# A change to a kernel

A Trainium2 kernel in Tile for eight cores. Each change is traced through the code before it is run; then its result is given, and at the end why.

## The inputs

From the reference program:

~~~python
D_MODEL = 1024
BATCH = 1
SEQ = 512
DEPTH = 1
CHUNK = 64
D_MIX = D_MODEL
D_RWKV = D_MIX // 2
D_CONV = D_MIX - D_RWKV
HEAD_SIZE = 64
N_HEADS = D_RWKV // HEAD_SIZE
LORA_W = 64
LORA_A = 64
LORA_G = 128
CONV_WIDTH = 31
D_FF = 2816
D_SHIFT = 3 * D_RWKV + LORA_W + LORA_A + LORA_G
D_IN = D_SHIFT + 2 * D_CONV
RMS_EPS = 1e-6
GN_EPS = 64e-5
LN_EPS = 1e-5
DECAY_SCALE = math.exp(-0.5)
kernel_name = "hybrid_rwkv7_conformer_conv_macaron_block"
_first_inputs = setup_float32
_narrow_inputs = setup_float32
~~~

The reference program's inputs, by name, type and shape, before any split over the cores:

~~~text
x: bfloat16 [1, 512, 1024]
ffn1_norm_pre: bfloat16 [1, 1024]
ffn1_norm_post: bfloat16 [1, 1024]
ffn1_w_gu: bfloat16 [1, 1024, 5632]
ffn1_w_down: bfloat16 [1, 2816, 1024]
mix_norm_pre: bfloat16 [1, 1024]
mix_norm_post: bfloat16 [1, 1024]
w_in: bfloat16 [1, 1024, 2816]
shift_mu: bfloat16 [1, 1792]
w_up: bfloat16 [1, 64, 512]
w0: bfloat16 [1, 512]
a_up: bfloat16 [1, 64, 512]
a0: bfloat16 [1, 512]
g_up: bfloat16 [1, 128, 512]
k_k: bfloat16 [1, 512]
k_a: bfloat16 [1, 512]
r_k: bfloat16 [1, 8, 64]
gn_w: bfloat16 [1, 512]
gn_b: bfloat16 [1, 512]
conv_dw: bfloat16 [1, 31, 512]
conv_b: bfloat16 [1, 512]
conv_ln_w: bfloat16 [1, 512]
conv_ln_b: bfloat16 [1, 512]
w_out: bfloat16 [1, 1024, 1024]
ffn2_norm_pre: bfloat16 [1, 1024]
ffn2_norm_post: bfloat16 [1, 1024]
ffn2_w_gu: bfloat16 [1, 1024, 5632]
ffn2_w_down: bfloat16 [1, 2816, 1024]
~~~

## The kernel

This version passes the check below.

~~~python
import math
import numpy as np
import ml_dtypes
from concourse import mybir, bass, libnrt
BF = mybir.dt.bfloat16
F32 = mybir.dt.float32
A = mybir.AluOpType
AF = mybir.ActivationFunctionType
G = [list(range(8))]
RMS_EPS = 1e-6
GN_EPS = 64e-5
LN_EPS = 1e-5
DECAY = math.exp(-0.5)
DFF = 2816
FS = DFF // 8
MT = (128, 128, 96)
def input_shard_spec():
    return {}
def _consts():
    i = np.arange(128)
    s, t = i[:, None], i[None, :]
    ident = (s == t).astype(np.float32)
    blk = (s // 32) == (t // 32)
    md = (blk & (s > t)).astype(np.float32)
    mdT = (blk & (s < t)).astype(np.float32)
    blk64 = (s // 64 == t // 64).astype(np.float32)
    cen = ident - blk64 / 64
    su = (s < t).astype(np.float32)
    iu = (s <= t).astype(np.float32)
    ones = np.ones((128, 128), np.float32)
    hb = np.zeros((128, 2), np.float32)
    hb[:64, 0] = 1
    hb[64:, 1] = 1
    stk32 = (s % 32 == t[:, :32]).astype(np.float32)
    stk64 = (s % 64 == t[:, :64]).astype(np.float32)
    return ident.astype(ml_dtypes.bfloat16), np.concatenate([md, mdT, blk64, cen, su, iu, ones, hb, blk, stk32, stk64], 1).astype(ml_dtypes.bfloat16)
def kernel(tc, ins, outs):
    nc = tc.nc
    sb = tc.sbuf_pool(name="sb", bufs=1)
    wk = tc.sbuf_pool(name="wk", bufs=2)
    pp = tc.psum_pool(name="pp", bufs=8)
    with sb as sb, wk as wk, pp as pp:
        _body(tc, nc, ins, outs, sb, wk, pp)
def _body(tc, nc, ins, outs, sb, wk, pp):
    V, S, PE, GP, SY = nc.vector, nc.scalar, nc.tensor, nc.gpsimd, nc.sync
    def ps(shape=(128, 512), dt=F32):
        return pp.tile(list(shape), dt, name="ps", tag="ps")
    def send(cc, i, out_ap, in_ap, **kw):
        inc = cc.remote_dma_broadcast_einops(out_ap, in_ap, remote_sem=cc.sems[i], **kw)
        cc.wait_inc(cc.sems[i], inc, acquire=[out_ap])
    def coll(out_ap, in_ap, stream, **kw):
        with tc.collective(replica_groups=G, shared_outs=[out_ap], sems=1, stream=stream) as cc:
            send(cc, 0, out_ap, in_ap, **kw)
    E = mybir.EngineType
    ALL = {E.PE, E.Activation, E.DVE, E.Pool, E.SP}
    region = tc.manual_schedule(engines=ALL)
    region.__enter__()
    warm = sb.tile([128, 512], BF, name="warm")
    V.memset(warm[:], 0.0)
    mh = sb.tile([128, 4], F32, name="mh")
    V.memset(mh[:], -0.5)
    epsv = sb.tile([128, 3], F32, name="epsv")
    V.memset(epsv[:], 0.0)
    V.memset(epsv[:, 0:1], RMS_EPS)
    pre = sb.tile([128, 1], F32, name="pre")
    S.activation(pre[:], epsv[:, 0:1], AF.Sqrt, bias=epsv[:, 0:1])
    x = ins["x"][0]
    xt = sb.tile([128, 4, 1024], BF, name="xt", tag="hT", bufs=2)
    xv = x.rearrange("(t p) d -> p t d", p=128)
    tab_i, tab_c = _consts()
    ident_t = sb.tile([128, 128], BF, name="ident")
    for t in range(4):
        SY.dma_start(out=xt[:, t, :], in_=xv[:, t, :])
        if t == 0:
            SY.dma_start(out=ident_t[:], in_=nc.inline_tensor(tab_i, name="ident_tab")[:, :])
    pid = SY.partition_id()
    pidg = GP.partition_id()
    pidp = PE.partition_id()
    tile, par = pidp // 2, pidp % 2 * 64
    prmB = sb.tile([16, 128], BF, name="prmB")
    GP.dma_start(out=prmB[0:8, :], in_=ins["ffn1_norm_pre"][0].rearrange("(k p) -> k p", p=128))
    cst = sb.tile([128, 8 * 128 + 98], BF, name="cst")
    ident = ident_t[:]
    md, mdT, blk64, cen = (cst[:, 128 * i:128 * (i + 1)] for i in range(4))
    suiu = cst[:, 512:768]
    ones = cst[:, 768:896]
    hb = cst[:, 896:898]
    blk, stk32, stk64 = cst[:, 898:1026], cst[:, 1026:1058], cst[:, 1058:1122]
    pairm = sb.tile([128, 128], F32, name="pairm")
    pa_ = sb.tile([128, 128], F32, name="pairh")
    smu = ins["shift_mu"]
    prmC = sb.tile([10, 128], BF, name="prmC")
    consts = [lambda: S.dma_start(out=prmC[0:1, :], in_=smu[0:1, 1664:1792]),
              lambda: S.dma_start(out=prmC[1:5, :], in_=ins["conv_ln_w"][0].rearrange("(j n) -> j n", j=4)),
              lambda: S.dma_start(out=prmC[9:10, :], in_=smu[0:1, 1536:1664]),
              lambda: S.dma_start(out=prmC[5:9, :], in_=ins["conv_ln_b"][0].rearrange("(j n) -> j n", j=4))]
    wgu = [sb.tile([128, 8, 2, FS], BF, name="wgu0", tag="wgu")]
    wd = [sb.tile([128, 3, 8, 1024], BF, name="wd0", tag="wd")]
    def loads_gu(w, dst):
        wv = w[0].rearrange("(k p) (g n) -> p k g n", p=128, g=2)
        return [lambda k=k, g=g: SY.dma_start(out=dst[:, k:k + 2, g, :],
                                              in_=wv[:, k:k + 2, g, bass.ds(pid * FS, FS)])
                for g in range(2) for k in range(0, 8, 2)]
    def loads_d(w, dst):
        wv = w[0].rearrange("(r x) n -> x r n", r=8)
        return [lambda m=m, r=r: SY.dma_start(out=dst[:MT[m], m, r, :], in_=wv[m * 128:m * 128 + MT[m], r, :])
                for m in range(3) for r in range(8)]
    prm = sb.tile([9, 128], BF, name="prm")
    prmD = sb.tile([16, 128], BF, name="prmD")
    V.memset(prmD[:], 0.0)
    c0 = slice(0, 64)
    small = [lambda: GP.dma_start(out=prm[0:3, c0],
                                  in_=smu[0][0:1536].rearrange("(j n) -> j n", j=3)[:, bass.ds(pidg * 64, 64)])]
    for row, nm in ((3, "w0"), (4, "a0"), (5, "k_k"), (6, "k_a"), (8, "conv_b")):
        small.append(lambda row=row, nm=nm: GP.dma_start(out=prm[row:row + 1, c0],
                                                         in_=ins[nm][:, bass.ds(pidg * 64, 64)]))
    small.append(lambda: GP.dma_start(out=prm[7:8, c0], in_=ins["r_k"][0][bass.ds(pidg, 1), :]))
    gains = {}
    def bc_gain(nm):
        t = sb.tile([128, 512], BF, name="g_" + nm)
        gains[nm] = t
        def go():
            return [SY.dma_start(out=t[64 * h:64 * h + 64, :],
                                 in_=ins[nm][0:1, 512 * h:512 * h + 512].to_broadcast([64, 512])) for h in range(2)]
        return go
    xs = sb.tile([128, 512], BF, name="xs")
    wup = sb.tile([128, 64], BF, name="wup")
    aup = sb.tile([128, 64], BF, name="aup")
    gup = sb.tile([128, 64], BF, name="gup")
    gnw = sb.tile([128, 64], BF, name="gnw")
    gnb = sb.tile([128, 64], BF, name="gnb")
    cdw = ins["conv_dw"][0][:, bass.ds(pidg * 64, 64)]
    small += [lambda: GP.dma_start(out=prmD[0:15, :].rearrange("j (w c) -> j w c", w=2),
                                   in_=cdw[0:30, :].rearrange("(j w) c -> j w c", w=2)),
              lambda: GP.dma_start(out=prmD[15:16, 0:64], in_=cdw[30:31, :])]
    grow = sb.tile([1, 2, 1024], BF, name="grow")
    orow = sb.tile([1, 64], BF, name="orow")
    V.memset(orow[:], 1.0)
    early = [lambda: SY.dma_start(out=grow[:, 0, :], in_=ins["ffn1_norm_post"][:, :]),
             lambda: SY.dma_start(out=grow[:, 1, :], in_=ins["mix_norm_pre"][:, :])]
    for nm in ("ffn1_norm_post", "mix_norm_pre"):
        gains[nm] = sb.tile([128, 512], BF, name="g_" + nm)
    ups = [lambda t=t, nm=nm, h=h: GP.dma_start(out=t[64 * h:64 * h + 64, :],
                                                   in_=ins[nm][0][:, bass.ds(pidg * 64, 64)])
              for t, nm in ((wup, "w_up"), (aup, "a_up")) for h in range(2)] + [
              lambda: GP.dma_start(out=gup[:], in_=ins["g_up"][0][:, bass.ds(pidg * 64, 64)])]
    for f in loads_gu(ins["ffn1_w_gu"], wgu[0]):
        f()
    for i, f in enumerate(loads_d(ins["ffn1_w_down"], wd[0])):
        f()
        if i >= 4 and early:
            early.pop(0)()
    SY.dma_start(out=cst[:], in_=nc.inline_tensor(tab_c, name="cst_tab")[:, :])
    wiv = ins["w_in"][0].rearrange("(k p) n -> p k n", p=128)
    wl = sb.tile([128, 8, 256], BF, name="wl")
    wp = sb.tile([128, 5, 8, 64], BF, name="wp")
    for k in range(0, 8, 4):
        SY.dma_start(out=wl[:, k:k + 4], in_=wiv[:, k:k + 4, 1536:1792])
    for j, base in enumerate((512, 0, 1024, 1792, 2304)):
        SY.dma_start(out=wp[:, j], in_=wiv[:, :, bass.ds(pid * 64 + base, 64)])
    wo = ins["w_out"][0]
    woa = sb.tile([128, 4, 1024], BF, name="woa")
    wob = sb.tile([128, 4, 1024], BF, name="wob")
    late = [lambda: SY.dma_start(out=gnw[:], in_=ins["gn_w"][:, bass.ds(pid * 64, 64)].to_broadcast([128, 64])),
            lambda: SY.dma_start(out=gnb[:], in_=ins["gn_b"][:, bass.ds(pid * 64, 64)].to_broadcast([128, 64]))]
    late += [lambda d=d: SY.dma_start(out=wob[:, 2 * d:2 * d + 2], in_=wo[512 + 256 * d:768 + 256 * d, :].rearrange(
        "(k p) n -> p k n", p=128)) for d in range(2)]
    late += [lambda d=d: SY.dma_start(out=woa[64 * d:64 * d + 64], in_=wo[256 * d:256 * d + 256, :].rearrange(
        "(r p) n -> p r n", p=64)) for d in range(2)]
    late += [bc_gain(nm) for nm in ("mix_norm_post", "ffn2_norm_pre", "ffn2_norm_post")]
    wgu.append(sb.tile([128, 8, 2, FS], BF, name="wgu1", tag="wgu"))
    wd.append(sb.tile([128, 3, 8, 1024], BF, name="wd1", tag="wd"))
    late += loads_gu(ins["ffn2_w_gu"], wgu[1]) + loads_d(ins["ffn2_w_down"], wd[1])
    def dep(inst, after):
        tc.add_manual_dep(inst.ins, after.ins.name, mybir.DependencyInfo(
            mybir.DependencyClass.Sync, mybir.DependencyReason.DATA), reason="order")
    def late_loads(n, after):
        for f in late[:n]:
            d = f()
            for i in d if isinstance(d, list) else [d]:
                dep(i, after)
        del late[:n]
    def rsqrt(src, add, n=1, op=A.add, dt=F32):
        p = src.shape[0]
        b = wk.tile([128, 4], dt, name="rs_b" + str(dt)[-4:])
        a = wk.tile([128, 4], F32, name="rs_a")
        V.tensor_scalar(a[:p, 0:n], src, add, None, op)
        GP.tensor_tensor(b[:p, 0:n], a[:p, 0:n], mh[:p, 0:n], A.pow)
        return b
    def warm_pe(n):
        p = ps()
        for _ in range(n):
            PE.matmul(p[:], warm[:, 0:128], warm[:], start=True, stop=True)
    warm_pe(8)
    g1T = sb.tile([128, 8], F32, name="g1T")
    xT = sb.tile([128, 8, 512], BF, name="xT", tag="hT", bufs=2)
    pt0 = ps((128, 1024), BF)
    ssx = []
    def square(t):
        ss = wk.tile([128, 1], F32, name=f"ss{t}", bufs=1)
        sq = wk.tile([128, 1024], BF, name="sq", tag="j2", bufs=4)
        if t == 1:
            V.tensor_tensor_reduce(sq[:], xt[:, t, :], xt[:, t, :], 1.0, 0.0, A.mult, A.add, ss[:])
        else:
            S.activation(sq[:], xt[:, t, :], AF.Square, accum_out=ss[:])
        ssx.append(ss)
    dgx, px = [None] * 4, {}
    def scale(t):
        sd = wk.tile([128, 1], F32, name=f"ms{t}", bufs=1)
        S.activation(sd[:], ssx[t][:], AF.Sqrt, scale=1.0 / 1024, bias=epsv[:, 0:1])
        r = wk.tile([128, 1], F32, name=f"r{t}", bufs=1)
        dgx[t] = (wk.tile([128, 128], BF, name=f"dgx{t}", bufs=1), r, sd)
    def flip(t):
        V.reciprocal(dgx[t][1][:], dgx[t][2][:])
        V.tensor_scalar(dgx[t][0][:], ident, dgx[t][1][:], None, A.mult)
        for q in range(2):
            px[t, q] = ps((128, 4, 128))
            for k in range(4):
                kk = 4 * q + k
                PE.matmul(px[t, q][:, k, :], xt[:, t, kk * 128:(kk + 1) * 128], dgx[t][0][:], start=True, stop=True)
    def evac_x(t, how):
        for q in range(2):
            if how[q] == "v":
                V.tensor_tensor(xT[:, 4 * q:4 * q + 4, t * 128:(t + 1) * 128], px[t, q][:],
                                g1T[:, 4 * q:4 * q + 4].unsqueeze(2).to_broadcast([128, 4, 128]), A.mult)
            else:
                for k in range(4):
                    S.activation(xT[:, 4 * q + k, t * 128:(t + 1) * 128], px[t, q][:, k, :], AF.Copy,
                                 scale=g1T[:, 4 * q + k:4 * q + k + 1])
    def start_x():
        square(0)
        square(1)
        scale(0)
        scale(1)
        square(2)
        scale(2)
        flip(0)
        PE.transpose(pt0[:, 0:8], prmB[0:8, :], ident[0:8, 0:8])
        flip(1)
        V.tensor_copy(g1T[:], pt0[:, 0:8])
        for f in small:
            f()
        warm_pe(3)
        evac_x(0, "vs")
        evac_x(1, "vv")
        square(3)
        scale(3)
    KS = (0, 1, 4, 5, 2, 3, 6, 7)
    def mm_acc(acc, lhsT, rhs, start, stop):
        for j in range(2):
            for h in range(2):
                mm = PE.matmul(acc[j][64 * h:64 * h + 64, 0:256], lhsT, rhs(512 * h + 256 * j),
                               start=start, stop=stop, tile_position=(0, 64 * h))
        return mm
    gate0 = {}
    def ffn(i, rhs, hook=None):
        recv = [sb.tile([128, 8, 64], BF, name=f"rc{i}_{m}", tag=f"rc{m}") for m in range(3)]
        with tc.collective(replica_groups=G, shared_outs=[rc[:] for rc in recv], sems=3, stream=f"ffn{i}") as cc:
            for m in range(3):
                ms = MT[m]
                g, u = ps(), ps()
                for half in range(2) if i == 0 and m == 0 else ():
                    for j, o in enumerate((g, u)):
                        for k in range(8):
                            PE.matmul(o[:, 256 * half:256 * half + 256], wgu[0][:, k, j, 0:128],
                                      xT[:, k, 256 * half:256 * half + 256], start=k == 0, stop=k == 7)
                        if half == 0 and j == 0:
                            flip(2)
                            flip(3)
                            evac_x(2, "vs")
                            evac_x(3, "vv")
                            S.activation(pre[:], epsv[:, 0:1], AF.Silu)
                            for f in consts:
                                f()
                first = i == 0 and m == 0
                for o, j, ks in () if first else ((g, 0, KS[0:4]), (u, 1, KS[0:4]), (g, 0, KS[4:]), (u, 1, KS[4:])):
                    for k in ks:
                        mm = PE.matmul(o[:ms, :], wgu[i][:, k, j, m * 128:m * 128 + ms], rhs(k),
                                       start=k == KS[0], stop=k == KS[-1])
                        gate0.setdefault(i, mm)
                sg = wk.tile([128, 512], BF, name="sg")
                S.activation(sg[:ms, :], g[:ms, :], AF.Silu)
                at = wk.tile([128, 512], BF, name="at", bufs=3)
                V.tensor_tensor(at[:ms, :], sg[:ms, :], u[:ms, :], A.mult)
                send(cc, m, recv[m][:ms], at[:ms, :].rearrange("p (s f) -> p s f", s=8),
                     rearrange="R p S f -> S p R f")
                if hook is not None:
                    hook(m)
        S.activation(pre[:], epsv[:, 0:1], AF.Sqrt, bias=epsv[:, 0:1])
        acc = (ps(), ps())
        for m in range(3):
            ms = MT[m]
            if hook is not None and m == 2:
                hook(3)
            for r in range(8):
                mm_acc(acc, recv[m][:ms, r, :], lambda lo: wd[i][:ms, m, r, lo:lo + 256],
                       m == 0 and r == 0, m == 2 and r == 7)
            if hook is not None and m == 2:
                hook(4)
        return acc
    def big(dt=F32):
        return wk.tile([128, 512], dt, name="big", tag="j2", bufs=4)
    sqj = sb.tile([128, 512], BF, name="sqj")
    sqk2 = sb.tile([128, 512], BF, name="sqk2")
    def stats(acc, xin, gpost, n, gpre=None):
        s4 = wk.tile([128, 4], F32, name="s4")
        if xin is xs:
            GP.tensor_tensor(ximg[:], xs[:], gm[:], A.mult)
        u = big()
        for j in range(2):
            o = slice(256 * j, 256 * j + 256)
            S.activation(sqj[:, o], acc[j][:, 0:256], AF.Square, accum_out=s4[:, j:j + 1])
            o = slice(256 - 256 * j, 512 - 256 * j)
            V.tensor_tensor(u[:, o], acc[1 - j][:, 0:256], gpost[:, o], A.mult)
        if n == 3:
            if pqx:
                V.tensor_scalar(c00[:], pqx.pop()[:, 0:1], RMS_EPS, None, A.add)
            S.activation(sqj[:], u[:], AF.Square, accum_out=s4[:, 3:4])
            V.tensor_tensor_reduce(sqk2[:], u[:], xin[:], 2.0, 0.0, A.mult, A.add, s4[:, 2:3])
        GP.tensor_tensor(s4[:, 1:2], s4[:, 0:1], s4[:, 1:2], A.add)
        pq = ps()
        PE.matmul(pq[:, 0:n], pairm[:], s4[:, 1:n + 1], start=True, stop=True)
        ug = None
        if n == 3:
            ug = big()
            V.tensor_tensor(ug[:], u[:], gpre, A.mult)
        c = wk.tile([128, 1], F32, name="sd")
        S.activation(c[:], pq[:, 0:1], AF.Sqrt, bias=epsv[:, 0:1])
        c3 = wk.tile([128, 3], F32, name="c3")
        if n == 3:
            V.tensor_copy(c3[:], pq[:, 0:3])
        a = wk.tile([128, 1], F32, name="pa")
        V.reciprocal(a[:], c[:])
        return u, c3, a, ug
    def resid_norm(acc, xin, c0, gpost, ximg, gpre, xout, name):
        hT = sb.tile([128, 2, 8, 256], BF, name=name, tag="hT", bufs=2)
        lo_ = name == "h1"
        with tc.collective(replica_groups=G, shared_outs=[hT[:, 0], hT[:, 1]] + ([la[:]] if lo_ else []),
                           sems=2 + lo_, stream=name) as cc:
            ss = resid_norm_body(cc, hT, acc, xin, c0, gpost, ximg, gpre, xout, name)
        def at_k(k, rs=slice(0, 8)):
            o = 64 * (2 * (k // 4) + k % 2)
            return hT[:, (k % 4) // 2, rs, o:o + 64]
        return at_k, ss
    def resid_norm_body(cc, hT, acc, xin, c0, gpost, ximg, gpre, xout, name):
        u, c3, a, ug = stats(acc, xin, gpost, 3, gpre)
        warm_pe(5)
        t = wk.tile([128, 1], F32, name="tq")
        V.scalar_tensor_tensor(t[:], c3[:, 2:3], a[:], c3[:, 1:2], A.mult, A.add)
        ss = sb.tile([128, 1], F32, name="ss_" + name)
        V.scalar_tensor_tensor(ss[:], t[:], a[:], c0[:], A.mult, A.add)
        sd2 = wk.tile([128, 1], F32, name="sd2")
        S.activation(sd2[:], ss[:], AF.Sqrt)
        if name == "h1":
            S.activation(pre[:], epsv[:, 0:1], AF.Exp)
        h = wk.tile([128, 512], BF, name="hn")
        r2 = wk.tile([128, 1], F32, name="rr2")
        dr = wk.tile([128, 128], BF, name="dgx")
        for j in range(2):
            o = slice(256 * j, 256 * j + 256)
            V.scalar_tensor_tensor(h[:, o], ug[:, o], a[:], ximg[:, o], A.mult, A.add)
            if j == 0:
                V.reciprocal(r2[:], sd2[:])
                V.tensor_scalar(dr[:], ident, r2[:], None, A.mult)
        hs = [wk.tile([128, 2, 2, 64], BF, name=f"hs{i}") for i in range(2)]
        for i, e in enumerate((V.tensor_copy, S.copy)):
            pt = ps((128, 2, 128))
            for j in range(2):
                q = 2 * i + j
                PE.matmul(pt[:, j, :], h[:, q * 128:(q + 1) * 128], dr[:], start=True, stop=True)
            e(hs[i][:], pt[:].rearrange("p q (h t) -> p h q t", h=2))
            send(cc, i, hT[:, i], hs[i][:].rearrange("p h q t -> p (h q t)"), repeat="R p f -> S p R f")
        if name == "h1":
            lora(cc, hs)
        else:
            S.activation(pre[:], epsv[:, 0:1], AF.Silu)
        V.scalar_tensor_tensor(xout[:], u[:], a[:], xin[:], A.mult, A.add)
        if name == "h1":
            V.tensor_scalar(rkb[:], hb, prmT[:, 7:8], None, A.mult)
            V.tensor_tensor(dwd[:], stk64.unsqueeze(1).to_broadcast([128, 16, 64]),
                            dwT[:].unsqueeze(2).to_broadcast([128, 16, 64]), A.mult)
        warm_pe(3 if name == "h1" else 6)
        return ss
    def lora(cc, hs):
        for j, col in ((0, 9), (1, 11)):
            pl = ps()
            for k in KS:
                PE.matmul(pl[:, 0:64], wl[:, k, 128 * j:128 * j + 128], hs[k % 4 // 2][:, k // 4, k % 2, :],
                          start=k == KS[0], stop=k == KS[-1])
            S.activation(ql[:, j, 1:65], pl[:, 0:64], AF.Copy, scale=prmT[:, col:col + 1])
            V.scalar_tensor_tensor(lo[:, j, 0:64], pl[:, 0:64], omu[:, col:col + 1], ql[:, j, 0:64], A.mult, A.add)
        V.tensor_copy(lo[:, :, 64:65], ql[:, :, 64:65])
        S.activation(lo[0:64, 0, 1:64], lo[0:64, 0, 1:64], AF.Tanh)
        S.activation(lo[:, 1, 1:64], lo[:, 1, 1:64], AF.Tanh)
        send(cc, 2, la[:], lo[:], repeat="R p j t -> S p R j t")
    dwT = sb.tile([128, 16], BF, name="dwT")
    prmT = sb.tile([128, 20], F32, name="prmT")
    omu = sb.tile([128, 12], F32, name="omu")
    hw = sb.tile([128, 6], F32, name="hw")
    dwd = sb.tile([128, 16, 64], BF, name="dwd")
    rkb = sb.tile([128, 2], BF, name="rkb")
    sx0 = sb.tile([128, 1], F32, name="sx0")
    mixed = (1, 0, 2)
    qh = sb.tile([128, 3, 257], F32, name="qh")
    V.memset(qh[0:64, :, 0:1], 0.0)
    ql = sb.tile([128, 2, 65], F32, name="ql")
    V.memset(ql[:, :, 0:1], 0.0)
    lo = sb.tile([128, 2, 66], BF, name="lo")
    V.memset(lo[:, :, 65:66], 0.0)
    la = sb.tile([128, 8, 2, 66], BF, name="la")
    pmc = sb.tile([128, 2], F32, name="pmc")
    V.memset(pmc[:, 0:1], 0.5 * DECAY)
    V.memset(pmc[:, 1:2], -0.5 * DECAY)
    N32 = sb.tile([128, 4, 128], BF, name="N32")
    N64 = sb.tile([128, 4, 128], BF, name="N64")
    GP.memset(N32[:], 0.0)
    GP.memset(N64[:], 0.0)
    cs = sb.tile([128, 2, 288], BF, name="cs")
    V.memset(cs[:, 0, 0:30], 0.0)
    V.memset(cs[64:128, :, 285:288], 0.0)
    rcv = sb.tile([64, 8, 64], BF, name="rcv")
    ra = sb.tile([128, 8, 64], BF, name="ra")
    pqx = []
    def prep(m):
        if m == 0:
            for h in range(2):
                p = ps()
                PE.matmul(p[0:64, :], ident[:, bass.ds(par, 64)],
                          xt[:, bass.ds(tile, 1), 512 * h:512 * h + 512].squeeze(1), start=True, stop=True)
                V.tensor_copy(xs[64 * h:64 * h + 64, :], p[0:64, :])
            GP.tensor_scalar(pa_[:], ident, 1.0 / 1024, None, A.mult)
            for h in range(2):
                o, q = slice(64 * h, 64 * h + 64), slice(64 - 64 * h, 128 - 64 * h)
                GP.tensor_scalar(pairm[:, o], ident[:, q], 1.0 / 1024, None, A.mult)
                GP.tensor_tensor(pairm[:, o], pairm[:, o], pa_[:, o], A.add)
        if m == 1:
            for g, t in enumerate((gp1, gm)):
                p = ps()
                for h in range(2):
                    PE.matmul(p[64 * h:64 * h + 64, :], orow[:], grow[:, g, 512 * h:512 * h + 512],
                              start=True, stop=True, tile_position=(0, 64 * h))
                S.activation(t[:], p[:], AF.Copy, scale=0.5 if g == 0 else 1.0)
        if m == 0:
            V.tensor_copy(prm[:, 64:128], prm[:, 0:64])
        if m == 2:
            for f in ups:
                f()
            pt = ps((128, 1024), BF)
            PE.transpose(pt[:, 0:16], prmD[:, :], ident[0:16, 0:16])
            PE.transpose(pt[:, 32:41], prm[:, :], ident[0:9, 0:9])
            PE.transpose(pt[:, 44:54], prmC[:], ident[0:10, 0:10])
            V.tensor_scalar(dwT[:], pt[:, 0:16], 0.5, None, A.mult)
            V.tensor_copy(prmT[:, 0:9], pt[:, 32:41])
            V.tensor_copy(prmT[:, 9:10], pt[:, 53:54])
            V.tensor_scalar(prmT[:, 11:12], pt[:, 44:45], 0.5, None, A.mult)
            V.tensor_scalar(prmT[:, 12:20], pt[:, 45:53], 0.5, None, A.mult)
            V.tensor_scalar(omu[:, 0:10], prmT[:, 0:10], -1.0, 1.0, A.mult, A.add)
            V.tensor_scalar(omu[:, 11:12], prmT[:, 11:12], -1.0, 0.5, A.mult, A.add)
            V.tensor_scalar(hw[:, 4:5], prmT[:, 5:6], 0.5, None, A.mult)
            V.tensor_scalar(hw[:, 5:6], prmT[:, 5:6], -1.0, None, A.mult)
            V.tensor_scalar(hw[:, 0:2], prmT[:, 3:5], 0.5, None, A.mult)
            V.tensor_scalar(hw[:, 2:3], prmT[:, 6:7], 0.5, None, A.mult)
            V.tensor_scalar(hw[:, 3:4], prmT[:, 6:7], -0.5, 1.0, A.mult, A.add)
        if m == 3:
            jx = big(BF)
            V.tensor_tensor_reduce(jx[:], xs[:], xs[:], 1.0, 0.0, A.mult, A.add, sx0[:])
        if m == 4:
            pqx.append(ps())
            PE.matmul(pqx[0][:, 0:1], pairm[:], sx0[:], start=True, stop=True)
    gp1, gm = gains["ffn1_norm_post"], gains["mix_norm_pre"]
    ximg = sb.tile([128, 512], F32, name="ximg")
    c00 = sb.tile([128, 1], F32, name="c00")
    start_x()
    acc = ffn(0, lambda k: xT[:, k, :], prep)
    x1 = sb.tile([128, 512], F32, name="x1")
    h1, ss1 = resid_norm(acc, xs, c00, gp1[:], ximg, gm[:], x1, "h1")
    def proj_half(w, p=None, ks=range(8)):
        if p is None:
            p = ps()
        for n in ks:
            k = KS[n]
            for h in range(2):
                mm = PE.matmul(p[64 * h:64 * h + 64, 0:256], w(k), h1(k, slice(4 * h, 4 * h + 4)),
                               start=n == 0, stop=n == 7, tile_position=(0, 64 * h))
                first.append(mm)
        return p
    first = []
    def mix_q(p, row):
        S.activation(qh[:, mixed.index(row), 1:257], p[:, 0:256], AF.Copy, scale=prmT[:, row:row + 1])
    def mix_v(p, row, out):
        q = qh[:, mixed.index(row), :]
        V.tensor_copy(q[64:128, 0:1], q[0:64, 256:257])
        V.scalar_tensor_tensor(out[:], p[:, 0:256], omu[:, row:row + 1], q[:, 0:256], A.mult, A.add)
    def f32t(name):
        return sb.tile([128, 256], F32, name=name, tag="t1", bufs=9)
    def v2(t):
        return t[:].rearrange("p (c t) -> p c t", c=2)
    def b2(m):
        return m.unsqueeze(1).to_broadcast([128, 2, 128])
    def b4(m):
        return m.unsqueeze(1).to_broadcast([128, 4, 128])
    mixc = tc.collective(replica_groups=G, shared_outs=[rcv[:], ra[:]], sems=2, stream="mix")
    cm = mixc.__enter__()
    pk = proj_half(lambda k: wp[:, 0, k, :], ks=range(4))
    late_loads(22, first[0])
    pr = proj_half(lambda k: wp[:, 1, k, :], ks=range(4))
    proj_half(lambda k: wp[:, 0, k, :], pk, range(4, 8))
    mix_q(pk, 1)
    kx = f32t("kx")
    V.tensor_tensor(la[:, 1:8, :, 0:1], la[:, 1:8, :, 0:1], la[:, 0:7, :, 64:65], A.add)
    S.activation(la[0:64, :, 0, 0:1], la[0:64, :, 0, 0:1], AF.Tanh)
    S.activation(la[:, :, 1, 0:1], la[:, :, 1, 0:1], AF.Tanh)
    pd, pa = ps(), ps()
    for o, p, up in ((0, pd, wup), (64, pa, aup)):
        for h in range(2):
            PE.matmul(p[64 * h:64 * h + 64, 0:256], up[o:o + 64, :], la[o:o + 64, 4 * h:4 * h + 4, 0, 0:64],
                      start=True, stop=True, tile_position=(o, 64 * h))
    proj_half(lambda k: wp[:, 1, k, :], pr, range(4, 8))
    mix_v(pk, 1, kx)
    thd = f32t("thd")
    S.activation(thd[:], pd[:, 0:256], AF.Tanh, scale=0.5, bias=hw[:, 0:1])
    sqk = sb.tile([128, 256], BF, name="sqk")
    S.activation(sqk[:], kx[:], AF.Square, scale=prmT[:, 5:6])
    tha = f32t("tha")
    S.activation(tha[:], pa[:, 0:256], AF.Tanh, scale=0.5, bias=hw[:, 1:2])
    cum = sb.tile([128, 257], F32, name="cum")
    V.memset(cum[:, 0:1], 0.0)
    Ep = sb.tile([128, 2, 129], F32, name="Ep")
    Em = sb.tile([128, 2, 129], F32, name="Em")
    bpm = sb.tile([128, 4], F32, name="bpm")
    pcp, pss = ps(), ps()
    pca, pcg, pbc = pcp, pcp[:, 256:512], pss[:, 256:512]
    knb = sb.tile([128, 4], BF, name="knb")
    def kn2_path():
        proj_half(lambda k: wp[:, 3, k, :], pca, range(4))
        for c in range(2):
            PE.matmul(pss[:, 2 * c:2 * c + 2], sqk[:, c * 128:(c + 1) * 128], hb, start=True, stop=True)
        proj_half(lambda k: wp[:, 3, k, :], pca, range(4, 8))
        kn2 = sb.tile([128, 4], F32, name="kn2")
        V.tensor_scalar(kn2[:], pss[:, 0:4], 1e-12, None, A.max)
        return kn2
    for c in range(2):
        V.tensor_tensor_scan(cum[:, 128 * c + 1:128 * c + 129], ones, thd[:, c * 128:(c + 1) * 128],
                             cum[:, 128 * c:128 * c + 1], A.add, A.add)
        V.tensor_scalar(bpm[:, 2 * c:2 * c + 2], pmc[:], cum[:, 128 * c + 64:128 * c + 65], None, A.mult)
        for e, sg in ((Ep, -0.5), (Em, 0.5)):
            S.activation(e[:, c, :], cum[:, 128 * c:128 * c + 129], AF.Exp, scale=sg * DECAY,
                         bias=bpm[:, 2 * c + (e is Em):2 * c + (e is Em) + 1])
    kn2 = kn2_path()
    bb = f32t("bb")
    V.scalar_tensor_tensor(bb[:], tha[:], 1.0, kx[:], A.add, A.mult)
    with nc.allow_low_precision(reason="matmul operand"):
        V.reciprocal(knb[:], kn2[:])
    proj_half(lambda k: wp[:, 4, k, :], pcg, range(2))
    for c in range(2):
        for h in range(2):
            PE.matmul(pbc[64 * h:64 * h + 64, c * 128:(c + 1) * 128],
                      knb[:, 2 * c + h:2 * c + h + 1].to_broadcast([128, 64]), ident,
                      start=True, stop=True, tile_position=(0, 64 * h))
    proj_half(lambda k: wp[:, 4, k, :], pcg, range(2, 8))
    pv = proj_half(lambda k: wp[:, 2, k, :], ks=range(4))
    mix_q(pr, 0)
    thg = f32t("thg")
    S.activation(thg[:], pcg[:, 0:256], AF.Tanh, scale=0.5)
    ZR = sb.tile([128, 2, 2, 128], BF, name="ZR")
    BT = sb.tile([128, 2, 128], BF, name="BT")
    KT = sb.tile([128, 2, 128], BF, name="KT")
    V.scalar_tensor_tensor(bb[:], bb[:], hw[:, 4:5], pbc[:, 0:256], A.mult, A.mult)
    V.scalar_tensor_tensor(ZR[:, :, 0, :], v2(kx), hw[:, 5:6], Ep[:, :, 0:128], A.mult, A.mult)
    V.tensor_tensor(BT[:], v2(bb), Em[:, :, 1:129], A.mult)
    fac = f32t("fac")
    GP.tensor_scalar(fac[:], tha[:], hw[:, 2:3], hw[:, 3:4], A.mult, A.add)
    kp = f32t("kp")
    GP.tensor_tensor(kp[:], kx[:], fac[:], A.mult)
    GP.tensor_tensor(KT[:], v2(kp), Em[:, :, 1:129], A.mult)
    rkk = sb.tile([128, 256], BF, name="rkk")
    sx = sb.tile([128, 512], BF, name="sx")
    GP.tensor_copy(sx[:].rearrange("p (r t) -> p r t", r=8), la[:, :, 1, 0:64])
    Nd = sb.tile([128, 4, 128], BF, name="Nd")
    NdT = sb.tile([128, 4, 128], BF, name="NdT")
    Azk = sb.tile([128, 4, 128], BF, name="Azk")
    Arb = sb.tile([128, 4, 128], BF, name="Arb")
    Ark = sb.tile([128, 4, 128], BF, name="Ark")
    psN, psA = [], []
    def n_parts(h):
        g = slice(2 * h, 2 * h + 2)
        for o in (0, 64):
            S.copy(N32[o + 32:o + 64, g, o:o + 32], psN[h][o + 32:o + 64, :, o:o + 32])
        S.copy(N64[64:128, g, 0:64], psN[h][64:128, :, 0:64])
    for h in range(2):
        q = slice(64 * h, 64 * h + 64)
        psN.append(ps((128, 2, 128)))
        psA.append(ps((128, 2, 128)))
        for c in range(2):
            PE.matmul(psN[h][:, c, :], ZR[q, c, 0, :], BT[q, c, :], start=True, stop=True, tile_position=(64 * h, 0))
        for c in range(2):
            PE.matmul(psA[h][:, c, :], BT[q, c, :], ZR[q, c, 0, :], start=True, stop=True, tile_position=(64 * h, 0))
    proj_half(lambda k: wp[:, 2, k, :], pv, range(4, 8))
    for h in range(2):
        g = slice(2 * h, 2 * h + 2)
        V.tensor_tensor(Nd[:, g, :], psN[h][:], b2(md), A.mult)
        V.tensor_tensor(NdT[:, g, :], psA[h][:], b2(mdT), A.mult)
        if h == 0:
            n_parts(0)
    rx = f32t("rx")
    def gs(g):
        return slice(2 * g, 2 * g + 2)
    def mm2(lhsT, rhs, g, dst, eng, add=None):
        p = ps((128, 2, 128))
        for c in range(2):
            i = 2 * g + c
            PE.matmul(p[:, c, :], lhsT[:, i, :], rhs[:, i, :], start=True, stop=True)
        if add is not None:
            V.tensor_tensor(dst[:, gs(g), :], p[:], add[:, gs(g), :], A.add)
        elif eng == "v":
            V.tensor_copy(dst[:, gs(g), :], p[:])
        else:
            S.copy(dst[:, gs(g), :], p[:])
    def mt(name):
        return sb.tile([128, 4, 128], BF, name=name, tag="mm", bufs=10)
    Gc = [sb.tile([128, 4, 32], BF, name=f"Gc{k}", tag="Gc", bufs=2) for k in range(4)]
    def level(lev, P, PT, fill):
        P_, PT_ = mt(f"P{lev}"), mt(f"PT{lev}")
        for g in range(2):
            mm2(PT, P, g, P_, "s")
            if lev < 4:
                mm2(P, PT, g, PT_, "v")
            fill(g)
        pG = ps((128, 4, 32))
        for i in range(4):
            r = Gc[lev - 2][:, i, :] if lev > 1 else stk32
            PE.matmul(pG[:, i, :], ident, r, start=True, stop=False)
            PE.matmul(pG[:, i, :], P[:, i, :], r, start=False, stop=True)
        if lev == 4:
            V.tensor_copy(Gc[lev - 1][:], pG[:])
        else:
            S.copy(Gc[lev - 1][:], pG[:])
        fill(2)
        return P_, PT_
    pc, pcn = [None], [0]
    def conv_mm(n):
        if pc[0] is None:
            pc[0] = ps()
        for j in range(pcn[0], min(pcn[0] + n, 16)):
            for h in range(2):
                PE.matmul(pc[0][64 * h:64 * h + 64, 0:256], dwd[:, j, :], cs[:, h, 2 * j:2 * j + 256],
                          start=j == 0, stop=j == 15, tile_position=(0, 64 * h))
        pcn[0] += n
    vx = sb.tile([128, 256], BF, name="vx")
    su, iu = suiu[:, 0:128], suiu[:, 128:256]
    def amat(kind, h):
        q = slice(64 * h, 64 * h + 64)
        g = slice(2 * h, 2 * h + 2)
        p = ps((128, 2, 128))
        l, j, dst = {"zk": (KT, 0, Azk), "rb": (BT, 1, Arb), "rk": (KT, 1, Ark)}[kind]
        for c in range(2):
            PE.matmul(p[:, c, :], l[q, c, :], ZR[q, c, j, :], start=True, stop=True, tile_position=(64 * h, 0))
        S.copy(dst[:, g, :], p[:])
    def hc(ap):
        return ap.rearrange("p (c h j) -> p h c j", c=2, h=2)
    def ic(ap):
        return ap.rearrange("p (h c) j -> p h c j", h=2)
    X0 = sb.tile([128, 4, 128], BF, name="X0")
    nat = sb.tile([128, 4, 4, 64], BF, name="nat")
    Bn, Kn, Vn, Vc = nat[:, 0], nat[:, 1], nat[:, 2], nat[:, 3]
    def glu(h):
        o = 64 * h
        V.scalar_tensor_tensor(cs[o:o + 64, h, 30 - h:286 - h], thg[o:o + 64, :], 1.0, pca[o:o + 64, 0:256],
                               A.add, A.mult)
    gn = sb.tile([128, 4, 64], F32, name="gn")
    bon = sb.tile([128, 4], F32, name="bon")
    gw2 = sb.tile([128, 4, 64], F32, name="gw2")
    bv = sb.tile([128, 4, 64], F32, name="bv")
    bvb = sb.tile([128, 4, 64], BF, name="bvb")
    dlo = sb.tile([64, 8], F32, name="dlo")
    dd = sb.tile([64, 4], F32, name="dd")
    GP.tensor_copy(dlo[:, 0:2], Ep[64:128, :, 128])
    GP.tensor_copy(dlo[:, 2:4], Em[64:128, :, 0])
    GP.tensor_tensor(dd[:, 0:1], Ep[0:64, 0, 128:129], Em[0:64, 1, 0:1], A.mult)
    GP.tensor_tensor(dd[:, 1:2], Ep[0:64, 1, 128:129], dlo[:, 2:3], A.mult)
    GP.tensor_tensor(dd[:, 2:3], dlo[:, 0:1], dlo[:, 3:4], A.mult)
    def fill1(g):
        if g == 0:
            glu(0)
            GP.tensor_copy(cs[0:64, 1, 0:30], cs[0:64, 0, 256:286])
            GP.tensor_copy(cs[64:128, 1, 0:29], cs[0:64, 0, 257:286])
            GP.tensor_copy(cs[64:128, 0, 29:285], cs[0:64, 0, 30:286])
        elif g == 1:
            n_parts(1)
            glu(1)
            GP.tensor_copy(cs[0:64, 1, 30:286], cs[64:128, 1, 29:285])
        else:
            mix_q(pv, 2)
    def fill2(g):
        if g == 1:
            mix_v(pv, 2, vx)
        elif g == 2:
            amat("zk", 0)
            amat("zk", 1)
            GP.tensor_tensor(Azk[:], Azk[:], b4(su), A.mult)
    def fill3(g):
        if g == 1:
            conv_mm(3)
        elif g == 2:
            pv2 = ps()
            for c in range(2):
                PE.matmul(pv2[:, 128 * c:128 * c + 128], vx[:, c * 128:(c + 1) * 128], cen, start=True, stop=True)
                PE.matmul(pv2[:, 256 + 128 * c:384 + 128 * c], vx[:, c * 128:(c + 1) * 128], ident,
                          start=True, stop=True)
            V.tensor_copy(ic(Vc), hc(pv2[:, 0:256]))
            S.copy(ic(Vn), hc(pv2[:, 256:512]))
            mix_v(pr, 0, rx)
    def fill4(g):
        if g == 0:
            ptz = ps((128, 1024), BF)
            for c in range(2):
                PE.transpose(ptz[:, c * 128:c * 128 + 128], ZR[:, c, 0, :], ident)
            S.copy(ic(X0[:, :, 0:64]), hc(ptz[:, 0:256]))
        elif g == 2:
            pav = ps((128, 4, 64))
            for i in range(4):
                PE.matmul(pav[:, i, :], Azk[:, i, :], Vc[:, i, :], start=True, stop=True)
            S.copy(X0[:, :, 64:128], pav[:])
            GP.tensor_mul(rkk[:], rx[:], kp[:])
            conv_mm(4)
    P, PT = level(1, Nd, NdT, fill1)
    P, PT = level(2, P, PT, fill2)
    P, PT = level(3, P, PT, fill3)
    P, PT = level(4, P, PT, fill4)
    TT = mt("TT")
    for g in range(2):
        p = ps((128, 2, 32))
        for c in range(2):
            PE.matmul(p[:, c, :], ident, Gc[3][:, 2 * g + c, :], start=True, stop=False)
            PE.matmul(p[:, c, :], P[:, 2 * g + c, :], Gc[3][:, 2 * g + c, :], start=False, stop=True)
        V.tensor_tensor(TT[:, gs(g), :].rearrange("p i (b j) -> p i b j", b=4),
                        p[:].unsqueeze(2).to_broadcast([128, 2, 4, 32]),
                        blk.rearrange("p (b j) -> p b j", b=4).unsqueeze(1).to_broadcast([128, 2, 4, 32]), A.mult)
    ptk = ps((128, 1024), BF)
    for j, src in enumerate((BT, KT)):
        for c in range(2):
            o = j * 256 + c * 128
            PE.transpose(ptk[:, o:o + 128], src[:, c, :], ident)
    pg = ps((128, 4, 64))
    for i in range(4):
        PE.matmul(pg[:, i, :], ones, gup[:], start=True, stop=False)
        PE.matmul(pg[:, i, :], sx[:, i * 128:i * 128 + 128], gup[:], start=False, stop=True)
    pbn = ps()
    for c in range(2):
        PE.matmul(pbn[:, 2 * c:2 * c + 2], rkk[:, c * 128:(c + 1) * 128], rkb[:], start=True, stop=True)
    S.activation(gn[:], pg[:], AF.Copy, scale=0.5)
    S.copy(bon[:].rearrange("p (h c) -> p h c", h=2), pbn[:, 0:4].rearrange("p (c h) -> p h c", c=2))
    GP.tensor_tensor(gw2[:], gn[:], gnw[:].unsqueeze(1).to_broadcast([128, 4, 64]), A.mult)
    GP.tensor_tensor(bv[:], Vn, bon[:].unsqueeze(2).to_broadcast([128, 4, 64]), A.mult)
    GP.tensor_tensor(bv[:], bv[:], gnb[:].unsqueeze(1).to_broadcast([128, 4, 64]), A.add)
    GP.tensor_tensor(bvb[:], bv[:], gn[:], A.mult)
    for j in range(2):
        S.copy(ic(nat[:, j]), hc(ptk[:, 256 * j:256 * j + 256]))
    conv_mm(2)
    V.tensor_tensor(ZR[:, :, 1, :], v2(rx), Ep[:, :, 1:129], A.mult)
    Q32, X1, X2 = (mt(n) for n in ("Q32", "X1", "X2"))
    EE = sb.tile([128, 4, 64], BF, name="EE")
    Q64 = sb.tile([64, 4, 64], BF, name="Q64")
    for g in range(2):
        mm2(N32, TT, g, Q32, "s")
        mm2(TT, X0, g, X1, "v")
        p = ps((128, 2, 64))
        for c in range(2):
            PE.matmul(p[:, c, :], TT[:, 2 * g + c, :], N64[:, 2 * g + c, 0:64], start=True, stop=True)
        S.copy(EE[:, gs(g), :], p[:])
    amat("rb", 0)
    amat("rb", 1)
    GP.tensor_tensor(Arb[:], Arb[:], b4(iu), A.mult)
    conv_mm(3)
    for g in range(2):
        mm2(Q32, X1, g, X2, "v", add=X1)
        p = ps((128, 2, 64))
        for c in range(2):
            i = 2 * g + c
            PE.matmul(p[0:64, c, :], EE[:, i, :], ident[:, 64:128], start=True, stop=False)
            PE.matmul(p[0:64, c, :], EE[:, i, :], Q32[:, i, 64:128], start=False, stop=True)
        S.copy(Q64[:, gs(g), :], p[0:64])
    amat("rk", 0)
    amat("rk", 1)
    GP.tensor_tensor(Ark[:], Ark[:], b4(iu), A.mult)
    conv_mm(4)
    sc = sb.tile([64, 512], BF, name="sc")
    for h in range(2):
        S.activation(sc[:, 256 * h:256 * h + 256], pc[0][64 * h:64 * h + 64, 0:256], AF.Identity,
                     bias=prmT[64 * h:64 * h + 64, 8:9])
    send(cm, 0, rcv[:], sc[:].rearrange("p (s f) -> p s f", s=8), rearrange="R p S f -> S p R f")
    MTs = sb.tile([64, 4, 64], BF, name="MTs")
    RpT = sb.tile([64, 4, 128], BF, name="RpT")
    for g in range(2):
        p = ps((128, 2, 128))
        for c in range(2):
            i = 2 * g + c
            PE.matmul(p[64:128, c, :], Q64[:, i, :], X2[0:64, i, :], start=True, stop=True, tile_position=(0, 64))
        V.tensor_tensor(X2[64:128, gs(g), :], p[64:128], X2[64:128, gs(g), :], A.add)
    X3 = X2
    ST = sb.tile([64, 4, 64], BF, name="ST")
    ssy = sb.tile([128, 4], F32, name="ssy")
    rsy = sb.tile([128, 4], F32, name="rsy")
    ya = sb.tile([128, 4, 64], BF, name="ya")
    sa = sb.tile([128, 512], BF, name="sa")
    pu = [ps(), ps(), ps()]
    py = {}
    def u_part(i):
        PE.matmul(pu[i][0:64, 0:64], Bn[:, i, :], X3[:, i, 64:128], start=True, stop=False)
        PE.matmul(pu[i][0:64, 0:64], Kn[:, i, :], Vc[:, i, :], start=False, stop=i == 0)
    def st_step(i):
        if i > 0:
            PE.matmul(pu[i][0:64, 0:64], MTs[:, i, :], ST[:, i, :], start=False, stop=True)
        V.tensor_scalar(ST[:, i + 1, :], pu[i][0:64, 0:64], dd[:, i:i + 1], None, A.mult)
    def mr(g):
        pmt = ps((64, 2, 64))
        prt = ps((64, 2, 128))
        for c in range(2):
            i = 2 * g + c
            PE.matmul(pmt[:, c, :], ident[:, 0:64], ident[:, 0:64], start=True, stop=False)
            PE.matmul(pmt[:, c, :], X3[:, i, 0:64], Bn[:, i, :], start=False, stop=True)
        S.copy(MTs[:, gs(g), :], pmt[:])
        for c in range(2):
            i = 2 * g + c
            PE.matmul(prt[:, c, :], ident[:, 64 * g:64 * g + 64], ZR[:, c, 1, :], start=True, stop=False)
            PE.matmul(prt[:, c, :], X3[:, i, 0:64], Arb[:, i, :], start=False, stop=True)
        S.copy(RpT[:, gs(g), :], prt[:])
    def y_part(i):
        py[i] = ps()
        PE.matmul(py[i][:, 0:64], Ark[:, i, :], Vc[:, i, :], start=True, stop=False)
        PE.matmul(py[i][:, 0:64], Arb[:, i, :], X3[:, i, 64:128], start=False, stop=i == 0)
        if i > 0:
            PE.matmul(py[i][:, 0:64], RpT[:, i, :], ST[:, i, :], start=False, stop=True)
    def y_sq(i):
        jy = wk.tile([128, 64], BF, name="jy")
        S.activation(jy[:], py[i][:, 0:64], AF.Square, accum_out=ssy[:, i:i + 1])
    def y_rs(i, n):
        g = slice(i, i + n)
        GP.tensor_scalar(rsy[:, g], ssy[:, g], 1.0 / 64, GN_EPS, A.mult, A.add)
        GP.tensor_tensor(rsy[:, g], rsy[:, g], mh[:, 0:n], A.pow)
    def y_out(i):
        V.scalar_tensor_tensor(ya[:, i, :], py[i][:, 0:64], rsy[:, i:i + 1], gw2[:, i, :], A.mult, A.mult)
    def y_fin(i, copy):
        p = ps((128, 2, 128))
        for c in range(2):
            for j, t in enumerate((ya, bvb)):
                for o in (0, 64):
                    PE.matmul(p[o:o + 64, c, :], t[:, i + c, :], ident, start=j == 0, stop=j == 1,
                              tile_position=(0, o))
        copy(sa[:, i * 128:i * 128 + 256].rearrange("p (c t) -> p c t", c=2), p[:])
    u_part(0)
    st_step(0)
    mr(0)
    u_part(1)
    st_step(1)
    mr(1)
    u_part(2)
    y_part(0)
    y_sq(0)
    y_part(1)
    y_sq(1)
    st_step(2)
    y_rs(0, 2)
    y_part(2)
    y_sq(2)
    ptc = ps((128, 1024), BF)
    for r in range(8):
        lastc = PE.transpose(ptc[0:64, r * 64:(r + 1) * 64], rcv[:, r, :], ident[0:64, 0:64])
    late_loads(5, lastc)
    y_part(3)
    y_sq(3)
    lst = sb.tile([64, 6], F32, name="lst")
    lmv = sb.tile([64, 2], F32, name="lmv")
    V.bn_stats(lst[:], ptc[0:64, 0:512])
    V.bn_aggr(lmv[:], lst[:])
    lr = rsqrt(lmv[:, 1:2], LN_EPS)
    y_rs(2, 2)
    warm_pe(5)
    ln = sb.tile([64, 512], BF, name="ln")
    ob = sb.tile([128, 4, 64], BF, name="ob")
    y_out(0)
    y_out(1)
    V.tensor_scalar(ln[:], ptc[0:64, 0:512], lmv[:, 0:1], lr[0:64, 0:1], A.subtract, A.mult)
    y_fin(0, S.copy)
    lz = f32t("lz")
    pto = [ps((128, 1024), BF) for _ in range(2)]
    for q in (2, 3, 0, 1):
        PE.transpose(pto[q > 0][:, q * 64:(q + 1) * 64], ln[:, q * 128:(q + 1) * 128], ident[0:64, 0:64])
    warm_pe(1)
    y_out(2)
    y_out(3)
    for q in (2, 3, 1):
        S.activation(lz[:, q * 64:q * 64 + 64], pto[q > 0][:, q * 64:q * 64 + 64], AF.Identity,
                     scale=prmT[:, 12 + q:13 + q], bias=prmT[:, 16 + q:17 + q])
    V.tensor_scalar(lz[:, 0:64], pto[0][:, 0:64], prmT[:, 12:13], prmT[:, 16:17], A.mult, A.add)
    y_fin(2, V.tensor_copy)
    warm_pe(3)
    lth = f32t("lth")
    S.activation(lth[:], lz[:], AF.Tanh)
    V.scalar_tensor_tensor(ob[:].rearrange("p q t -> p (q t)"), lth[:], 1.0, lz[:], A.add, A.mult)
    send(cm, 1, ra[:], sa[:].rearrange("p (s f) -> p s f", s=8), rearrange="R p S f -> S p R f")
    mixc.__exit__(None, None, None)
    S.activation(pre[:], epsv[:, 0:1], AF.Sqrt, bias=epsv[:, 0:1])
    V.tensor_tensor(ximg[:], x1[:], gains["ffn2_norm_pre"][:], A.mult)
    V.tensor_scalar(gains["ffn2_norm_post"][:], gains["ffn2_norm_post"][:], 0.5, None, A.mult)
    accm = (ps(), ps())
    for q in range(4):
        mm_acc(accm, ob[:, q, :], lambda lo: wob[:, q, lo:lo + 256], q == 0, False)
    V.tensor_copy(ra[64:128, 0:4, :], ra[64:128, 4:8, :])
    for r in range(4):
        fa = mm_acc(accm, ra[:, r, :], lambda lo: woa[:, r, lo:lo + 256], False, r == 3)
    late_loads(4, fa)
    x2 = sb.tile([128, 512], F32, name="x2")
    h2, _ = resid_norm(accm, x1, ss1, gains["mix_norm_post"][:], ximg, gains["ffn2_norm_pre"][:], x2, "h2")
    acc2 = ffn(1, h2, lambda m: late_loads(99, gate0[1]) if m == 0 else None)
    finb = sb.tile([128, 2, 8, 256], BF, name="fin", tag="hT", bufs=2)
    fin = [finb[:, j] for j in range(2)]
    GP.memset(finb[:], 0.0)
    x3 = wk.tile([128, 512], BF, name="hn")
    u, _, a, _ = stats(acc2, x2, gains["ffn2_norm_post"][:], 1)
    for j in range(2):
        cols = slice(256 * j, 256 * j + 256)
        V.scalar_tensor_tensor(x3[:, cols], u[:, cols], a[:], x2[:, cols], A.mult, A.add)
    region.__exit__(None, None, None)
    ov = outs[0][0].rearrange("(r t) d -> t r d", t=64)
    with tc.collective(replica_groups=G, shared_outs=[finb[:]], sems=2, stream="fin") as cc:
        for arm in tc.SwitchCoreId([E.Pool], n=256):
            rank = arm.logical % 8
            node = arm.node_id_4 & 1
            target = libnrt.logical_to_physical_core_id(arm.logical - rank, node, trn_type="TRN2")
            pa = libnrt.PhysicalAddress.from_phys(target)
            mask = libnrt.get_dma_mask_from_physical(arm.pa.phys, target)
            for j in range(2):
                cc.remote_dma(fin[j][:, rank, :], x3[:, 256 * j:256 * j + 256], remote_sem=cc.sems[j],
                              pid=pa.pnc, routing_id=pa.rid, dma_engine_mask=mask)
            if rank == 0:
                for j in range(2):
                    n = sum(bin(libnrt.get_dma_mask_from_physical(
                        libnrt.logical_to_physical_core_id(arm.logical + q, node, trn_type="TRN2"), target)).count("1")
                        for q in range(8))
                    cc.wait_inc(cc.sems[j], n, acquire=[fin[j]])
    for j in range(2):
        for h in range(2):
            o = 512 * h + 256 * j
            SY.dma_start(out=ov[:, :, o:o + 256], in_=fin[j][64 * h:64 * h + 64])
~~~

## The check

Each version is built for the chip and then run in the instruction-level simulator with its race detector on. The run must end, and the outputs must be finite and agree with the reference within bounds. A version can fail by a data race, a semaphore race, a deadlock, NaN or inf, wrong values, a read of memory that it has not written, or a refusal by the build. The simulator fills memory that was never written with NaN and refuses most reads of bytes that still belong to an earlier tile. Tile gives a tile its slot at its first write; tiles of one tag take their slots in the order in which the code first writes them, while other ready work may be reordered; a deadlock over slots is found when the kernel is built.

## Change 1, to the kernel above

~~~diff
--- before.py
+++ after.py
@@ -136,8 +136,8 @@
     grow = sb.tile([1, 2, 1024], BF, name="grow")
     orow = sb.tile([1, 64], BF, name="orow")
     V.memset(orow[:], 1.0)
-    early = [lambda: SY.dma_start(out=grow[:, 0, :], in_=ins["ffn1_norm_post"][:, :]),
-             lambda: SY.dma_start(out=grow[:, 1, :], in_=ins["mix_norm_pre"][:, :])]
+    for g, nm in enumerate(("ffn1_norm_post", "mix_norm_pre")):
+        GP.dma_start(out=grow[:, g, :], in_=ins[nm][:, :])
     for nm in ("ffn1_norm_post", "mix_norm_pre"):
         gains[nm] = sb.tile([128, 512], BF, name="g_" + nm)
     ups = [lambda t=t, nm=nm, h=h: GP.dma_start(out=t[64 * h:64 * h + 64, :],
@@ -148,8 +148,6 @@
         f()
     for i, f in enumerate(loads_d(ins["ffn1_w_down"], wd[0])):
         f()
-        if i >= 4 and early:
-            early.pop(0)()
     SY.dma_start(out=cst[:], in_=nc.inline_tensor(tab_c, name="cst_tab")[:, :])
     wiv = ins["w_in"][0].rearrange("(k p) n -> p k n", p=128)
     wl = sb.tile([128, 8, 256], BF, name="wl")
@@ -240,11 +238,18 @@
         V.tensor_copy(g1T[:], pt0[:, 0:8])
         for f in small:
             f()
-        warm_pe(3)
+        warm_pe(2)
+        pgr = [ps() for _ in range(2)]
+        for g in range(2):
+            for h in range(2):
+                PE.matmul(pgr[g][64 * h:64 * h + 64, :], orow[:], grow[:, g, 512 * h:512 * h + 512],
+                          start=True, stop=True, tile_position=(0, 64 * h))
         evac_x(0, "vs")
         evac_x(1, "vv")
         square(3)
         scale(3)
+        for g, nm in enumerate(("ffn1_norm_post", "mix_norm_pre")):
+            S.activation(gains[nm][:], pgr[g][:], AF.Copy, scale=0.5 if g == 0 else 1.0)
     KS = (0, 1, 4, 5, 2, 3, 6, 7)
     def mm_acc(acc, lhsT, rhs, start, stop):
         for j in range(2):
@@ -433,15 +438,6 @@
                 o, q = slice(64 * h, 64 * h + 64), slice(64 - 64 * h, 128 - 64 * h)
                 GP.tensor_scalar(pairm[:, o], ident[:, q], 1.0 / 1024, None, A.mult)
                 GP.tensor_tensor(pairm[:, o], pairm[:, o], pa_[:, o], A.add)
-        if m == 1:
-            for g, t in enumerate((gp1, gm)):
-                p = ps()
-                for h in range(2):
-                    PE.matmul(p[64 * h:64 * h + 64, :], orow[:], grow[:, g, 512 * h:512 * h + 512],
-                              start=True, stop=True, tile_position=(0, 64 * h))
-                S.activation(t[:], p[:], AF.Copy, scale=0.5 if g == 0 else 1.0)
-        if m == 0:
-            V.tensor_copy(prm[:, 64:128], prm[:, 0:64])
         if m == 2:
             for f in ups:
                 f()
~~~

### Trace

1. The hunks, in diff order.
- Hunk 1: the `early` list of two `SY.dma_start` into `grow` [1,2,1024] becomes two immediate `GP.dma_start`, same sources and destinations.
- Hunk 2: the `early.pop(0)()` lines leave the `wd[0]` load loop.
- Hunk 3, in `start_x`: `warm_pe(3)` becomes `warm_pe(2)`; two PSUM tiles `pgr` of tag "ps" get four matmuls from `orow` and `grow`; after `scale(3)` two `S.activation` write `gains[nm]`.
- Hunk 4, in `prep`: the `m == 1` broadcast block goes, and so do `if m == 0:` and `V.tensor_copy(prm[:, 64:128], prm[:, 0:64])`.

2. Hunk 1. Is `grow` complete before its new reader? The GP DMAs write `grow[:, 0, :]` and `grow[:, 1, :]`, 1024 bf16 each on partition 0. The matmul reads `grow[:, g, 512*h:512*h+512]`, so g=0,h=0 reads 0:512 and g=1,h=1 reads 512:1024 of row 1. Each range lies in a written row, and Tile makes the reader wait for the DMA. Source and destination are both bf16 under a plain copy, which the Pool queue may issue. The DMAs wait on no compute, so they complete early. This closes on `GP.dma_start(out=grow[:, g, :], in_=ins[nm][:, :])`.

3. Hunk 2. Is `early` still named somewhere? Its definition and its only uses (`if i >= 4 and early`, `early.pop(0)()`) all go. No dangling name remains.

4. Hunk 3, operand legality. `orow[:]` is [1,64] bf16, written by `V.memset(orow[:], 1.0)`; the moving operand is [1,512]; the output `pgr[g][64*h:64*h+64, :]` is 64 partitions by 512 fp32, or 2048 bytes, exactly one bank. `tile_position=(0, 64*h)` agrees with output start partitions 0 and 64. Both halves have `start=True`. Does the second clear the first's bits? The Trainium skill's PSUM page limits the cleared zone to the bank times the quadrants written: h=0 writes quadrants 0-1, h=1 writes 2-3. Nothing accumulates in any case. The two matmuls are column tiles in the same row tile, so the different-row-tile hazard does not arise.

5. Hunk 3, slots. First writes of tag "ps" by code order: warm 1; `px[0,0]`, `px[0,1]` 2-3; `pt0` 4 (its tile() call is earlier, its first write is `PE.transpose(pt0[:, 0:8], ...)`); `px[1,0]`, `px[1,1]` 5-6; the second warm 7; `pgr[0]` 8; `pgr[1]` 9; then `g` 10, `px[2,*]` 11-12, `px[3,*]` 13-14, `u` 15. With eight slots, tile 9 needs one of the earlier tiles freed: warm 1 has no reader beyond its matmuls, so it is free. Tiles 10-15 (`g` is 10) can take the slots of `px[0,0]`, freed by `evac_x(0, "vs")` on V; of `px[0,1]`, freed by the S half; of `pt0`, freed by `V.tensor_copy(g1T[:], pt0[:, 0:8])`; of `px[1,*]`, freed by `evac_x(1, "vv")`; and of warm 7.

6. Could the in-order queues form a cycle? PE at `pgr` waits for `grow` and a free bank. V's `evac_x(0)` and `evac_x(1)` wait for `px`, written before `pgr` on PE, and for `g1T`. S runs `evac_x(0)` q=1, `square(3)`, `scale(3)`, then the two gain activations, which need only `pgr`. S's later `evac_x(2)` comes after those, and PE's `flip(2)` needs nothing after it. The `m == 1` tiles at 16-17 want the `pgr` slots, freed by those S activations. Every edge points back in code order, so there is no cycle.

7. Hunk 3, names and order of the gains. `gains["ffn1_norm_post"]` and `gains["mix_norm_pre"]` are made in the loop after `grow`, before `start_x()` is called. Their readers use `gp1[:]` and `gm[:]`, in `stats` after the first `ffn`; `gp1, gm = gains[...]` names the same tiles. Scale 0.5 for g=0 and 1.0 for g=1 match the removed block. `AF.Copy` is in every set by the ScalarE page, so no table matter arises before the Silu preload. The moved work closes.

8. Hunk 4, the removed `m == 1` block. It wrote only `gp1` and `gm`, both now written in step 7's lines. Its two PSUM tiles disappear with it. Closes.

9. Hunk 4, the removed `prm` copy. Who else writes `prm[:, 64:128]`? `prm` is [9,128]. The list `small` writes `prm[0:3, c0]`, `prm[row:row + 1, c0]` for rows 3, 4, 5, 6 and 8, and `prm[7:8, c0]`, with `c0 = slice(0, 64)`. Thus all nine rows are written on columns 0:64 only. No memset covers `prm` (the one beside it is `V.memset(prmD[:], 0.0)`). The added lines of the diff contain no replacement copy.

10. Is the upper half read? At m=2: `PE.transpose(pt[:, 32:41], prm[:, :], ident[0:9, 0:9])`. The input is all 128 columns of nine partitions, so 64 columns by 9 rows are unwritten. `prm` is a single tile of its own default tag in `sb` with `bufs=1`, so no earlier tile of its tag could have filled them; they hold the NaN fill. The transposed result places columns 64:128 on PSUM partitions 64-127, columns 32-40.

11. How far does it spread? `V.tensor_copy(prmT[:, 0:9], pt[:, 32:41])` carries it to partitions 64-127; `omu[:, 0:10]`, `hw` and `rkb` follow. `mix_q` uses `scale=prmT[:, row:row + 1]` on all 128 partitions, and `S.activation(sc..., bias=prmT[64*h:64*h+64, 8:9])` uses the upper half for h=1. So the values are needed, and no later write replaces them. The fault does not depend on scheduling.

12. The remaining parts of `prep`: `prmD` is memset whole before its DMAs, and `prmC` rows 0, 1-4, 5-8 and 9 are all loaded by `consts`. Only `prm` is left half written.

13. Weighing: the moved broadcast is sound in operands, slots and order. The deleted duplication leaves `prm[:, 64:128]` without a writer, and the transpose in the first FFN's `prep(2)` reads it on every schedule. The first symptom is that read of never-written memory; NaN in the decay, mix and conv paths would be its consequence if the run went on. The forecast is a failure by an unwritten read, with NaN as the nearest alternative label.

Verdict before the run: it reads memory that it has not written, or goes out of bounds (chance of passing: 3 in 100).

### Result

The version produced NaN or inf.

~~~text
concourse.bass_interp.WorkerFailure: Worker process crashed during simulation: 1 (exit code 1), 2 (exit code 1), 3 (exit code 1), 4 (exit code 1), 5 (exit code 1), 6 (exit code 1), 7 (exit code 1), 8 (exit code 1)
Worker 1 raised bass_rust.NonfiniteError: ps_469 has 576 nan elements, 50%
(The other workers' errors are in this exception's `raised`, and on stderr.)
~~~

## Trying a fix

Steps 9 and 10 of the trace found this fault. The message's 576 nan elements are the 64 unwritten columns of `prm` times its 9 rows, and 50% is that half of the 128 by 9 output of `PE.transpose(pt[:, 32:41], prm[:, :], ...)`. Restoring the deleted copy supplies them.

~~~diff
--- before.py
+++ after.py
@@ -439,4 +439,5 @@
                 GP.tensor_scalar(pairm[:, o], ident[:, q], 1.0 / 1024, None, A.mult)
                 GP.tensor_tensor(pairm[:, o], pairm[:, o], pa_[:, o], A.add)
+            V.tensor_copy(prm[:, 64:128], prm[:, 0:64])
         if m == 2:
             for f in ups:
~~~

The copy again fills columns 64:128 of all nine rows at m == 0, before the transpose at m == 2, from rows that the `small` loads write in `start_x`. It stands in the same place of the Vector order as in the passing version. The remaining risk lies in the moved broadcast: two more PSUM tiles before `g` and `u` in eight slots, whose releases all come earlier in each queue. The run stopped only at `V.tensor_copy(prmT[:, 0:9], pt[:, 32:41])`, which reads the transpose's output, so later code is unseen, but the gains are unchanged. Chance of passing: 93 in 100.

The patched version passed the check.

The pass confirms that the restored copy cures the fault, and that the moved broadcast runs with it; the patched version was not run on a chip. The copy adds no wait beyond the passing kernel's and gives up no part of the move. No run tested a hunk of the move alone, so none is proven by itself. `prm` was the one tile that the change left half written; the printed code shows no other place to mend.

## Why change 1 failed

The deciding rule is in the code: a transpose that takes a whole tile needs a writer for each of its columns whose transposed values a later instruction reads, and the loads of `prm` write `c0 = slice(0, 64)` alone. In the passing kernel `V.tensor_copy(prm[:, 64:128], prm[:, 0:64])` at `m == 0` filled the other 64 columns before the transpose at `m == 2`.

On a chip the harm is real, though not run: the code gives partitions 64-127 no parameters, so leftover SBUF bytes would serve as mix factors, decay and gate biases and the convolution bias. A finite fill would only hide this.

The trace in hindsight. The trace found the right cause, but the forecast symptom was not met: an unwritten read was forecast and the check reported NaN. Steps 9 and 10 decided it.

Step 13 is false in "The first symptom is that read of never-written memory": the run stopped on a NonfiniteError, and the check's result was NaN or inf.

Step 6 is false in "The `m == 1` tiles at 16-17": tiles 16-17 are the two `p = ps()` of `prep(0)`, called by `hook(0)`; the `g` and `u` of `m == 1` are 18-19. The dependence still points back, since the gain activations precede them.

The patched version keeps the moved broadcast and passes, which bears out the conclusion of steps 5 and 6 that slots and queues form no cycle. No second fault showed.

To carry over. When a change deletes a block beside a moved one, list every buffer that the deleted lines wrote and find another writer for each range that a later instruction reads, here the upper half of a parameter tile that a whole-tile transpose consumes.
